# A change to a kernel

A Trainium2 kernel in Tile for eight cores. Each change is traced through the code before it is run; then its result is given, and at the end why.

## The inputs

From the reference program:

~~~python
D_MODEL = 1024
BATCH = 1
SEQ = 1024
DEPTH = 2
D_MIX = D_MODEL
GLA_HEADS = 4
GLA_WIDTH = D_MIX // 2
GLA_DV = GLA_WIDTH // GLA_HEADS
GLA_DK = GLA_DV // 2
GLA_LOWRANK = 16
GLA_TAU = 16.0
GLA_CHUNK = 64
DIL_HEADS = 4
DIL_WIDTH = D_MIX - GLA_WIDTH
DIL_HD = DIL_WIDTH // DIL_HEADS
DIL_PATTERNS = ((128, 1), (512, 4), (2048, 16))
ROPE_THETA = 10000.0
EPS = 1e-6
IN_SIZES = (GLA_HEADS * GLA_DK, GLA_HEADS * GLA_DK, GLA_WIDTH, GLA_WIDTH, GLA_LOWRANK,
            DIL_WIDTH, DIL_WIDTH, DIL_WIDTH, DIL_WIDTH)
IN_COLS = sum(IN_SIZES)
kernel_name = "hybrid_gla_dilated_parallel_heads"
_drawn_inputs = setup_float32
def setup_float32(seed: int = 0) -> dict:
    key = jax.random.key(0)
    ks = jax.random.split(key, 14)
    f = jnp.float32
    nrm = lambda k, shape, s: jax.random.normal(k, shape, f) * s
    return {
        "x": nrm(ks[0], (BATCH, SEQ, D_MODEL), 1.0),
        "c": nrm(ks[1], (BATCH, D_MODEL), 1.0),
        "w_ada": nrm(ks[2], (DEPTH, D_MODEL, 3 * D_MODEL), D_MODEL ** -0.5),
        "b_ada": nrm(ks[3], (DEPTH, 3 * D_MODEL), 0.02),
        "g_pre": 1.0 + nrm(ks[4], (DEPTH, D_MODEL), 0.02),
        "w_in": nrm(ks[5], (DEPTH, D_MODEL, IN_COLS), D_MODEL ** -0.5),
        "w_gate_up": nrm(ks[6], (DEPTH, GLA_LOWRANK, GLA_HEADS * GLA_DK), GLA_LOWRANK ** -0.5),
        "b_gate_up": nrm(ks[7], (DEPTH, GLA_HEADS * GLA_DK), 0.1),
        "g_gla": 1.0 + nrm(ks[8], (DEPTH, GLA_WIDTH), 0.02),
        "g_dil": 1.0 + nrm(ks[9], (DEPTH, DIL_WIDTH), 0.02),
        "w_out": nrm(ks[10], (DEPTH, D_MIX, D_MODEL), D_MIX ** -0.5),
        "g_post": 1.0 + nrm(ks[11], (DEPTH, D_MODEL), 0.02),
    }
def setup_float32(seed=0):
    import zlib
    import numpy as np
    out = dict(_drawn_inputs(seed))
    spreads = {}
    factors = {'g_gla': 4.886, 'g_dil': 5.12, 'g_post': 3.809}
    for name, (base, spread) in spreads.items():
        noise = np.random.default_rng([zlib.crc32(name.encode()), seed]).standard_normal(out[name].shape)
        drawn = base * np.exp(spread * noise) if base else spread * noise
        out[name] = __import__('jax').numpy.asarray(drawn.astype(out[name].dtype))
    for name, factor in factors.items():
        out[name] = (out[name] * factor).astype(out[name].dtype)
    return out
def setup_inputs():
    return {k: jnp.asarray(v).astype(jnp.bfloat16) for k, v in setup_float32(0).items()}
~~~

## The kernel

This version passes the check below.

~~~python
import contextlib
import numpy as np
import ml_dtypes
import concourse.bass as bass
from concourse import mybir
from concourse.libnrt import PhysicalAddress
from concourse.replica_groups import get_dma_mask_from_physical, get_hbm_peer, logical_to_physical_core_id
BF = mybir.dt.bfloat16
F32 = mybir.dt.float32
ACT = mybir.ActivationFunctionType
ALU = mybir.AluOpType
AX = mybir.AxisListType
GROUPS = [list(range(8))]
EPS = 1e-6
NEG = -1e30
def input_shard_spec():
    r8 = ("core_a", "core_b", "hbm")
    return {
        "x": (None, r8, None),
        "w_ada": (None, None, r8),
        "b_ada": (None, r8),
    }
def make_tables():
    n = np.arange(128)
    u, tm = n // 64, n % 64
    same = u[:, None] == u[None, :]
    le = tm[:, None] <= tm[None, :]
    tb = (same & le) / 16.0
    te = (same & ~le) / 16.0
    ind = np.stack([(u == 0), (u == 1)], 1) / 16.0
    amask = (same & le).astype(np.float32)
    ident = np.eye(128)
    rot = np.zeros((128, 128))
    for m in range(64):
        rot[m + 64, m] = -1.0
        rot[m, m + 64] = 1.0
    ones = np.ones((128, 128))
    mean = np.full((128, 128), 1.0 / 128.0)
    q = np.arange(128)[:, None]
    k = np.arange(128)[None, :]
    own_add, own_c = [], []
    for dl in (3, 2, 1, 0):
        d = 128 * dl + q - k
        c = ((d >= 0) & (d <= 64)).astype(int) + ((d >= 0) & (d <= 256) & (d % 2 == 0)) + ((d >= 0) & (d % 8 == 0))
        own_add.append(np.where(c > 0, 0.0, NEG))
        own_c.append(c.T.astype(np.float32))
    own_c += [np.ones((128, 128)), np.ones((128, 128))]
    oth = []
    for s in range(2):
        row = []
        for dl in (1, 0):
            dist = 2 * (128 * dl + q - k) + 2 * s - 1
            row.append(np.where((dist >= 0) & (dist <= 128), 0.0, NEG))
        oth.append(np.concatenate(own_add + row, 1))
    cst = np.concatenate([tb, -tb, te, ind, amask, ident, rot, ones, mean] + own_c, 1)
    f = 10000.0 ** (-np.arange(0, 128, 2, dtype=np.float64) / 128.0)
    cs = np.zeros((2, 128, 1024))
    for par in range(2):
        ang = np.concatenate([f, f])[:, None] * (2 * np.arange(512) + par)[None, :]
        cs[par, :, :512] = np.cos(ang)
        cs[par, :, 512:] = np.sin(ang)
    b = ml_dtypes.bfloat16
    return cst.astype(b), np.stack(oth, 0).astype(b), cs.astype(b)
O_TB, O_NB, O_TE, O_IND = 0, 128, 256, 384
O_AM = 386
O_ID = O_AM + 128
O_ROT = O_ID + 128
O_ONE = O_ROT + 128
O_MEAN = O_ONE + 128
O_C = O_MEAN + 128
O_END = O_C + 768
def kernel(tc, ins, outs):
    nc = tc.nc
    x_d, out_d = ins["x"], outs[0]
    cst_np, oth_np, cs_np = make_tables()
    idn_d = nc.inline_tensor(np.eye(128).astype(ml_dtypes.bfloat16), name="idn_tab")
    cst_d = nc.inline_tensor(cst_np, name="cst_tab")
    oth_d = nc.inline_tensor(oth_np, name="oth_tab")
    cs_d = nc.inline_tensor(cs_np, name="cs_tab")
    flag_d = nc.inline_tensor(np.stack([np.zeros((128, 1)), np.ones((128, 1))]).astype(np.float32), name="flag_tab")
    pid = nc.partition_id()
    s_ = pid % 2
    h_ = pid // 2
    half_ = pid // 4
    with contextlib.ExitStack() as es:
        es.enter_context(tc.manual_schedule(engines={mybir.EngineType.PE, mybir.EngineType.SP}))
        es.enter_context(nc.allow_low_precision("bf16 compute"))
        es.enter_context(nc.allow_non_contiguous_dma("small vectors"))
        P1 = es.enter_context(tc.sbuf_pool(name="p1", bufs=1))
        P2 = es.enter_context(tc.sbuf_pool(name="p2", bufs=1))
        P3 = es.enter_context(tc.sbuf_pool(name="p3", bufs=2))
        PB = es.enter_context(tc.psum_pool(name="pb", bufs=2))
        PS = es.enter_context(tc.psum_pool(name="ps", bufs=4))
        def ps(dt=F32):
            return PS.tile([128, 512 if dt == F32 else 1024], dt, name="bank")
        def ps2():
            return PB.tile([128, 1024], F32, name="wide")
        nc.scalar.preload_act_table_set("natural_log_exp_and_others")
        modT = [P1.tile([128, 8, 3], F32, name=f"modT{l}") for l in range(2)]
        hP = [[P1.tile([128, 2, 8, 128], BF, name=f"hP{l}_{i}") for i in range(4)] for l in range(2)]
        stR = [P1.tile([64, 8, 128], BF, name=f"stR{l}") for l in range(2)]
        rg = [P1.tile([128, 8, 128], BF, name=f"rg{l}") for l in range(2)]
        rd = [P1.tile([128, 8, 64], BF, name=f"rd{l}") for l in range(2)]
        kX = [P1.tile([128, 512], BF, name=f"kX{l}") for l in range(2)]
        vX = [P1.tile([128, 4, 128], BF, name=f"vX{l}") for l in range(2)]
        fin = [P1.tile([128, 7, 256], BF, name=f"fin{i}") for i in range(4)]
        for i in range(4):
            nc.gpsimd.memset(fin[i][:].rearrange("p r f -> p (r f)").bitcast(F32), 0.0)
        shared = [t[:] for t in (modT + hP[0] + hP[1] + stR + rg + rd + fin + kX + vX)]
        xb = P1.tile([128, 1024], BF, name="xb")
        vecC = P1.tile([8, 128], BF, name="vecC")
        vecA = P1.tile([22, 128], BF, name="vecA")
        vecB = P1.tile([20, 128], BF, name="vecB")
        idn = P1.tile([128, 128], BF, name="idn")
        wa = [P1.tile([128, 8, 384], BF, name=f"wa{l}", tag="wa") for l in range(2)]
        cst = P1.tile([128, O_END], BF, name="cst")
        csr = P1.tile([128, 1024], BF, name="csr")
        mk = P1.tile([128, 768], BF, name="mk")
        flag = P1.tile([128, 1], F32, name="flag")
        W = [{nm: P1.tile([128, 8, 320 if nm == "G" else 128], BF, name=f"W{nm}{l}") for nm in "GKQzZV"} for l in range(2)]
        wlr = [P1.tile([128, 8, 16], BF, name=f"wlr{l}") for l in range(2)]
        wup = [P1.tile([16, 64], BF, name=f"wup{l}") for l in range(2)]
        bgz = [P1.tile([128, 64], BF, name=f"bgz{l}") for l in range(2)]
        wo = [[P1.tile([128, 4, 1024], BF, name=f"wo{l}_{i}", tag=f"wo{i}") for i in range(2)] for l in range(2)]
        gate_t = [P1.tile([128, 4], BF, name=f"gate_t{l}") for l in range(5)]
        epst = P1.tile([128, 1], F32, name="epst")
        nc.vector.memset(epst[:], EPS)
        warm = P1.tile([128, 512], BF, name="warm")
        nc.vector.memset(warm[:], 0.0)
        zero8 = P1.tile([64, 8], F32, name="zero8")
        nc.vector.memset(zero8[:], 0.0)
        dd = P1.tile([64, 9], F32, name="dd")
        nc.vector.memset(dd[:, 0:1], 1.0)
        for l in range(2):
            nc.vector.memset(bgz[l][:], 0.0)
        SEG = {"q": (0, 64), "k": (256, 64), "v": (512, 128), "z": (1024, 128),
               "K": (2064, 128), "Q": (1552, 128), "V": (2576, 128), "Z": (3088, 128)}
        GOFF = {"q": 0, "k": 64, "v": 192}
        def load_seg(eng, l, names):
            wv = ins["w_in"][l].rearrange("(k p) c -> p k c", p=128)
            for nm in names:
                off, n = SEG[nm]
                dst = W[l]["G"][:, :, GOFF[nm]:GOFF[nm] + n] if nm in GOFF else W[l][nm][:]
                eng.dma_start(out=dst, in_=wv[:, :, bass.ds(h_ * n + off, n)])
        def load_lr(eng, l):
            wv = ins["w_in"][l].rearrange("(k p) c -> p k c", p=128)
            eng.dma_start(out=wlr[l][:], in_=wv[:, :, 1536:1552])
            eng.dma_start(out=wup[l][:], in_=ins["w_gate_up"][l][:, bass.ds(h_ * 64, 64)])
            eng.dma_start(out=bgz[l][0:1, :], in_=ins["b_gate_up"][l:l + 1, bass.ds(h_ * 64, 64)])
        nc.sync.dma_start(out=xb[:], in_=x_d[0])
        nc.scalar.dma_start(out=idn[:], in_=idn_d[:, :])
        nc.scalar.dma_start(out=wa[0][:], in_=ins["w_ada"][0].rearrange("(k p) c -> p k c", p=128))
        nc.sync.dma_start(out=vecC[:], in_=ins["c"][0].rearrange("(k p) -> k p", p=128))
        nc.sync.dma_start(out=vecA[0:16, :], in_=ins["g_pre"].rearrange("l (k p) -> (l k) p", p=128))
        nc.sync.dma_start(out=vecA[16:22, :], in_=ins["b_ada"].rearrange("l (k p) -> (l k) p", p=128))
        load_lr(nc.sync, 0)
        load_seg(nc.sync, 0, "qkv")
        nc.sync.dma_start(out=vecB[0:16, :], in_=ins["g_post"].rearrange("l (k p) -> (l k) p", p=128))
        nc.sync.dma_start(out=vecB[16:18, :], in_=ins["g_gla"][:, bass.ds(h_ * 128, 128)])
        nc.sync.dma_start(out=vecB[18:20, :], in_=ins["g_dil"][:, bass.ds(h_ * 128, 128)])
        def after(dst, src):
            nc.vector.tensor_copy(dst, src)
        def late_loads(src):
            after(W[0]["K"][0:1, 0, 0:4], src)
            load_seg(nc.sync, 0, "K")
            nc.sync.dma_start(out=cst[:, 0:O_C], in_=cst_d[:, 0:O_C])
            load_seg(nc.sync, 0, "Q")
            nc.sync.dma_start(out=csr[:], in_=cs_d[bass.ds(s_, 1), :, :].rearrange("a p n -> p (a n)"))
            nc.sync.dma_start(out=flag[:], in_=flag_d[bass.ds(s_, 1), :, :].rearrange("a p n -> p (a n)"))
            load_seg(nc.sync, 0, "VzZ")
            nc.sync.dma_start(out=mk[:], in_=oth_d[bass.ds(s_, 1), :, :].rearrange("a p n -> p (a n)"))
            nc.sync.dma_start(out=cst[:, O_C:O_END], in_=cst_d[:, O_C:O_END])
            load_wo(0, 0)
        def gate(i, src):
            nc.sync.dma_start(out=gate_t[i][0:src.shape[0], :], in_=src)
        def load_wo(l, hf):
            e = slice(4 * hf, 4 * hf + 4)
            nc.sync.dma_start(out=wo[l][hf][:], in_=ins["w_out"][l].rearrange("(k p) c -> p k c", p=128)[:, e, :])
        ident = idn[:]
        om = P1.tile([128, 256], BF, name="om")
        nc.vector.memset(om[:, 0:128], 1.0)
        nc.vector.memset(om[:, 128:256], 1.0 / 128.0)
        onesm = om[:, 0:128]
        meanm = om[:, 128:256]
        cc = es.enter_context(tc.collective(replica_groups=GROUPS, shared_outs=shared, sems=24))
        sems = list(cc.sems)
        def bcast(dst, src, **kw):
            sem = sems.pop(0)
            inc = cc.remote_dma_broadcast_einops(dst, src, remote_sem=sem, **kw)
            cc.wait_inc(sem, inc, acquire=[dst])
        def to_partner(dst, src):
            sem = sems.pop(0)
            for arm in tc.SwitchCoreId([mybir.EngineType.Pool], n=128):
                peer = get_hbm_peer(arm.pa)
                cc.remote_dma(dst, src, remote_sem=sem, pid=peer.peer_pid, routing_id=peer.peer_routing_id,
                              dma_engine_mask=peer.peer_dma_mask)
            cc.wait_inc(sem, 16, acquire=[dst])
        def rstd_of(ss, n, name):
            t = P2.tile([128, 1], F32, name=name + "_a")
            nc.scalar.activation(t[:], ss, ACT.Ln, scale=1.0 / n, bias=epst[:])
            o = P2.tile([128, 1], F32, name=name + "_b")
            nc.scalar.activation(o[:], t[:], ACT.Exp, scale=-0.5)
            return o
        cT = P1.tile([128, 8], F32, name="cT")
        VT = P1.tile([128, 50], F32, name="VT")
        sc = P1.tile([128, 8], BF, name="c_s")
        def cond_vector():
            pv0 = ps(BF)
            nc.tensor.transpose(pv0[:, 0:8], vecC[:], idn[0:8, 0:8])
            nc.vector.tensor_copy(cT[:], pv0[:, 0:8])
            pv2 = ps(BF)
            nc.tensor.transpose(pv2[:, 0:22], vecA[:], idn[0:22, 0:22])
            e = P1.tile([128, 8], F32, name="c_e")
            nc.scalar.activation(e[:], cT[:], ACT.Exp, scale=-1.0)
            nc.scalar.activation(e[:], e[:], ACT.Ln, bias=1.0)
            r = P1.tile([128, 8], F32, name="c_r")
            nc.scalar.activation(r[:], e[:], ACT.Exp, scale=-1.0)
            nc.vector.tensor_tensor(sc[:], cT[:], r[:], ALU.mult)
            nc.vector.tensor_copy(VT[:, 8:30], pv2[:, 0:22])
        def vec_late():
            pv1 = ps(BF)
            nc.tensor.transpose(pv1[:, 0:20], vecB[:], idn[0:20, 0:20])
            nc.vector.tensor_copy(VT[:, 30:50], pv1[:, 0:20])
        mods = {}
        def mod_mine(l):
            pm = ps()
            for m in range(3):
                for k in range(8):
                    nc.tensor.matmul(pm[:, m:m + 1], wa[l][:, k, m * 128:(m + 1) * 128], sc[:, k:k + 1],
                                     start=(k == 0), stop=(k == 7))
            mm = P1.tile([128, 3], F32, name=f"mod_mine{l}")
            nc.vector.tensor_tensor(mm[:], pm[:, 0:3], VT[:, 24 + 3 * l:27 + 3 * l], ALU.add)
            bcast(modT[l][:], mm[:], repeat="R p f -> S p R f")
        def mod_use(l):
            mt = modT[l][:].rearrange("p a b -> p (a b)")
            gs = P1.tile([128, 8], F32, name=f"gs{l}")
            nc.vector.scalar_tensor_tensor(gs[:], mt[:, 8:16], 1.0, VT[:, 8 + 8 * l:16 + 8 * l], ALU.add, ALU.mult)
            ggc = P1.tile([128, 8], BF, name=f"ggc{l}")
            mods[l] = (mt, gs, ggc)
        def gate_bcast(l):
            ggc = mods[l][2]
            ggb = P1.tile([128, 1024], BF, name=f"ggb{l}", tag="ggb")
            for hf in range(2):
                pg = ps()
                for d in range(4):
                    e = hf * 4 + d
                    nc.tensor.matmul(pg[:, d * 128:(d + 1) * 128], ggc[:, e:e + 1].to_broadcast([128, 128]), ident,
                                     start=True, stop=True)
                nc.scalar.copy(ggb[:, hf * 512:(hf + 1) * 512], pg[:])
            return ggb
        def fold_a(l):
            plr = ps(BF)
            for k in range(8):
                nc.tensor.transpose(plr[0:16, k * 128:(k + 1) * 128], wlr[l][:, k, :], ident)
            lrT = P2.tile([16, 1024], BF, name="lrT")
            nc.vector.tensor_copy(lrT[:], plr[0:16, 0:1024])
            return lrT
        def fold_b(l, lrT):
            pwz = ps()
            for k in range(8):
                nc.tensor.matmul(pwz[:, k * 64:(k + 1) * 64], lrT[:, k * 128:(k + 1) * 128], wup[l][:], start=True, stop=True)
            nc.vector.tensor_copy(W[l]["G"][:, :, 128:192], pwz[:].rearrange("p (k c) -> p k c", k=8))
        def turn(parts):
            pt = [ps(), ps()]
            for k in (0, 4, 1, 5, 2, 6, 3, 7):
                c = slice(k * 128, (k + 1) * 128)
                for n, (xbf, dg) in enumerate(parts):
                    nc.tensor.matmul(pt[k // 4][:, (k % 4) * 128:(k % 4 + 1) * 128], xbf[:, c], dg[:],
                                     start=(n == 0), stop=(n == len(parts) - 1))
            return pt
        def send_h(l, pt):
            mt, gs, _ = mods[l]
            hm = P1.tile([128, 4, 2, 128], BF, name=f"hm{l}", tag="hm")
            for i in range(4):
                nc.scalar.activation(hm[:, i, 0, :], pt[0][:, i * 128:(i + 1) * 128], ACT.Identity,
                                     bias=mt[:, i:i + 1], scale=gs[:, i:i + 1])
                k = i + 4
                nc.vector.tensor_scalar(hm[:, i, 1, :], pt[1][:, i * 128:(i + 1) * 128], gs[:, k:k + 1], mt[:, k:k + 1],
                                        ALU.mult, ALU.add)
                bcast(hP[l][i][:], hm[:, i], repeat="R p k f -> S p k R f")
            return hm
        def keep_busy(n, lh=None):
            pw = ps()
            for _ in range(n):
                nc.tensor.matmul(pw[:], ident if lh is None else lh, warm[:], start=True, stop=True)
        def silu_gate(pz, g, name):
            e = P2.tile([128, 512], F32, name="sg_e", tag="sg_e")
            nc.scalar.activation(e[:], pz[:], ACT.Exp, scale=-1.0)
            nc.scalar.activation(e[:], e[:], ACT.Ln, bias=1.0)
            r = P2.tile([128, 512], BF, name="sg_r")
            nc.scalar.activation(r[:], e[:], ACT.Exp, scale=-1.0)
            zg = P2.tile([128, 512], BF, name=name, tag=name)
            nc.vector.scalar_tensor_tensor(zg[:], pz[:], g, r[:], ALU.mult, ALU.mult)
            return zg
        def layer(l, xt, sxx, last, mid, residual, at_state, at_rg, at_rd):
            w = W[l]
            wG = w["G"]
            order = [0, 4, 1, 5, 2, 6, 3, 7]
            def hk(k):
                return hP[l][k % 4][:, k // 4]
            def own(k):
                return hk(k).rearrange("p r (j q) -> p (r j) q", q=2)[:, :, bass.ds(s_, 1)].rearrange("p a q -> p (a q)")
            pg = ps2()
            pgv = pg[:].rearrange("p (t c) -> p t c", t=4)
            gvp = ps()
            pk = ps()
            pq = ps()
            def k_proj(i):
                nc.tensor.matmul(pk[:], w["K"][:, order[i], :], own(order[i]), start=(i == 0), stop=(i == 7))
            def q_proj(i):
                nc.tensor.matmul(pq[:], w["Q"][:, order[i], :], own(order[i]), start=(i == 0), stop=(i == 7))
            for i, k in enumerate(order):
                if l == 1 and i >= 2:
                    k_proj(i - 2)
                    q_proj(i - 2)
                for t in range(4):
                    lh = hk(k)[:, bass.ds(4 * s_ + t, 1), :].rearrange("p a f -> p (a f)")
                    nc.tensor.matmul(pgv[:, t, 0:192], lh, wG[:, k, 0:192], start=(i == 0 and t % 2 == 0), stop=False)
                    nc.tensor.matmul(gvp[:, t * 128:(t + 1) * 128], lh, wG[:, k, 192:320],
                                     start=(i == 0 and t == 0), stop=(i == 7 and t == 3))
            for t in range(4):
                nc.tensor.matmul(pgv[:, t, 128:192], onesm, bgz[l][:], start=False, stop=(t % 2 == 1))
            la_a = P2.tile([128, 4, 64], F32, name="la_a")
            nc.scalar.activation(la_a[:], pgv[:, :, 128:192], ACT.Abs)
            nc.scalar.activation(la_a[:], la_a[:], ACT.Exp, scale=-1.0)
            nc.scalar.activation(la_a[:], la_a[:], ACT.Ln, bias=1.0)
            la = P2.tile([128, 4, 64], BF, name="la")
            nc.vector.scalar_tensor_tensor(la[:], pgv[:, :, 128:192], 0.0, la_a[:], ALU.min, ALU.subtract)
            for i in range(6 if l == 1 else 0, 8):
                k_proj(i)
            kb = P2.tile([128, 512], BF, name="kb")
            nc.scalar.copy(kb[:], pk[:])
            for i in range(6 if l == 1 else 0, 8):
                q_proj(i)
            qb = P2.tile([128, 512], BF, name="qb")
            nc.vector.tensor_copy(qb[:], pq[:])
            def rotate_in(src):
                ra = P3.tile([128, 512], BF, name="ra")
                rc = P3.tile([128, 512], BF, name="rc")
                nc.vector.tensor_tensor(ra[:], src, csr[:, 0:512], ALU.mult)
                nc.vector.tensor_tensor(rc[:], src, csr[:, 512:1024], ALU.mult)
                return ra, rc
            rk0 = rotate_in(kb[:])
            rq = rotate_in(qb[:])
            gv = P2.tile([128, 4, 128], BF, name="gv")
            nc.vector.tensor_copy(gv[:].rearrange("p t c -> p (t c)"), gvp[:])
            nc.vector.tensor_tensor(mods[l][2][:], mods[l][0][:, 16:24], VT[:, 30 + 8 * l:38 + 8 * l], ALU.mult)
            ggb = gate_bcast(l)
            pe = ps2()
            laf = la[:].rearrange("p t c -> p (t c)")
            def decay():
                nc.tensor.matmul(pe[:, 512:768], cst[:, O_TE:O_TE + 128], laf, start=True, stop=True)
                for i, o in enumerate((O_TB, O_NB)):
                    nc.tensor.matmul(pe[:, i * 256:(i + 1) * 256], cst[:, o:o + 128], laf, start=True, stop=True)
                for t in range(4):
                    nc.tensor.matmul(pe[0:64, 768 + 2 * t:770 + 2 * t], la[:, t, :], cst[:, O_IND:O_IND + 2], start=True, stop=True)
            pv_ = ps()
            def v_block(b):
                for i, k in enumerate(order):
                    lh = hk(k)[:, 2 * b:2 * b + 2, :].rearrange("p r (j q) -> p (r j) q", q=2)[:, :, bass.ds(s_, 1)]
                    nc.tensor.matmul(pv_[:, b * 128:(b + 1) * 128], lh.rearrange("p a q -> p (a q)"), w["V"][:, k, :],
                                     start=(i == 0), stop=(i == 7))
            def rotate(rin, name, scale=None):
                ra, rc = rin
                pr = ps()
                nc.tensor.matmul(pr[:], ident, ra[:], start=True, stop=False)
                nc.tensor.matmul(pr[:], cst[:, O_ROT:O_ROT + 128], rc[:], start=False, stop=True)
                o = P2.tile([128, 512], BF, name=name)
                if scale is not None:
                    nc.scalar.mul(o[:], pr[:], scale)
                else:
                    nc.scalar.copy(o[:], pr[:])
                return o
            v_block(0)
            v_block(1)
            decay()
            kO = rotate(rk0, "kO")
            to_partner(kX[l][:], kO[:])
            E = P2.tile([128, 3, 4, 64], F32, name="E")
            nc.scalar.activation(E[:].rearrange("p i t c -> p (i t c)"), pe[:, 0:768], ACT.Exp)
            nc.scalar.activation(dd[:, 1:9], pe[0:64, 768:776], ACT.Exp)
            kend = P2.tile([128, 4, 64], BF, name="kend")
            nc.vector.tensor_tensor(kend[:], pgv[:, :, 64:128], E[:, 2], ALU.mult)
            qke = P2.tile([128, 4, 2, 64], BF, name="qke")
            nc.vector.tensor_tensor(qke[:], pgv[:, :, 0:128].rearrange("p t (i c) -> p t i c", i=2),
                                    E[:, 0:2].rearrange("p i t c -> p t i c"), ALU.mult)
            v_block(2)
            v_block(3)
            qT = rotate(rq, "qT", 128.0 ** -0.5)
            vr = P2.tile([128, 4, 128], BF, name="vr")
            nc.scalar.copy(vr[:].rearrange("p b f -> p (b f)"), pv_[:])
            to_partner(vX[l][:], vr[:])
            pcs = ps2()
            for n in range(8):
                t, u = n // 2, n % 2
                nc.tensor.matmul(pcs[0:64, u * 512 + t * 128:u * 512 + (t + 1) * 128], kend[64 * u:64 * u + 64, t, :],
                                 gv[64 * u:64 * u + 64, t, :], start=True, stop=True)
            ptq = ps(BF)
            for t in range(4):
                nc.tensor.transpose(ptq[:, t * 128:(t + 1) * 128], qke[:, t].rearrange("p i c -> p (i c)"), ident)
            qeT = P2.tile([64, 512], BF, name="qeT")
            nc.scalar.mul(qeT[:], ptq[0:64, 0:512], 0.125)
            keT = P2.tile([64, 512], BF, name="keT")
            nc.vector.tensor_copy(keT[:], ptq[64:128, 0:512])
            Sf = P2.tile([64, 8, 128], F32, name="Sf", tag="Sf")
            Sb = P2.tile([64, 8, 128], BF, name="Sb")
            def cs_of(n):
                return pcs[0:64, (n % 2) * 512 + (n // 2) * 128:(n % 2) * 512 + (n // 2 + 1) * 128]
            nc.vector.tensor_copy(Sf[:, 0, :], cs_of(0))
            for n in range(1, 8):
                o = Sb[:, 7, :] if n == 7 else Sf[:, n, :]
                nc.vector.scalar_tensor_tensor(o, Sf[:, n - 1, :], dd[:, n + 1:n + 2], cs_of(n), ALU.mult, ALU.add)
            bcast(stR[l][:], Sb[:, 7, :], repeat="R p f -> S p R f")
            at_state()
            nc.gpsimd.tensor_copy(Sb[:, 0:7, :], Sf[:, 0:7, :])
            D = P2.tile([64, 8], F32, name="D")
            nc.vector.tensor_tensor_scan(D[:], dd[:, 0:8], zero8[:], flag[0:64, :], ALU.mult, ALU.add)
            qdT = P2.tile([64, 8, 64], BF, name="qdT")
            nc.gpsimd.tensor_tensor(qdT[:], qeT[:].rearrange("p (n i) -> p n i", n=8),
                                    D[:].unsqueeze(2).to_broadcast([64, 8, 64]), ALU.mult)
            def intra():
                pA = ps()
                for t in range(4):
                    nc.tensor.matmul(pA[:, t * 128:(t + 1) * 128], keT[:, t * 128:(t + 1) * 128], qeT[:, t * 128:(t + 1) * 128], start=True, stop=True)
                return pA
            def scores(b):
                no, nx = 128 * (b + 1), (256 if b else 128)
                sc_ = ps2()
                q_b = qT[:, b * 128:(b + 1) * 128]
                nc.tensor.matmul(sc_[:, 512 - no:512], q_b, kO[:, 0:no], start=True, stop=True)
                nc.tensor.matmul(sc_[:, 768 - nx:768], q_b, kX[l][:, no - nx:no], start=True, stop=True)
                ms = P3.tile([128, 768], F32, name="ms")
                nm = P3.tile([128, 1], F32, name="nm")
                def cols(t):
                    if b:
                        return t[:, 512 - no:768]
                    return t[:, 256:768].rearrange("p (a c) -> p a c", a=2)[:, :, 128:256]
                nc.vector.tensor_tensor_reduce(cols(ms), cols(sc_), cols(mk), -1.0, 1e30, ALU.add, ALU.min, nm[:])
                pr = P3.tile([128, 768], BF, name="prob", bufs=4)
                po_ = pr[:, 0:no + nx]
                nc.scalar.activation(po_ if b else po_.rearrange("p (a c) -> p a c", a=2), cols(ms), ACT.Exp, scale=-1.0, bias=nm[:])
                return pr
            def weigh(b, pr):
                nch = b + 1 + (2 if b else 1)
                pt = ps(BF)
                for j in range(nch):
                    nc.tensor.transpose(pt[:, j * 128:(j + 1) * 128], pr[:, j * 128:(j + 1) * 128], ident)
                pT = P3.tile([128, 768], BF, name="pT", bufs=4)
                c0 = O_C + 128 * (3 - b)
                nc.vector.tensor_tensor(pT[:, 0:nch * 128], pt[:, 0:nch * 128], cst[:, c0:c0 + nch * 128], ALU.mult)
                return pT
            def pv(b, pT, pOD, c):
                nch = b + 1 + (2 if b else 1)
                for j in range(nch):
                    vt = vr[:, j, :] if j <= b else vX[l][:, b - (nch - 1 - j), :]
                    nc.tensor.matmul(pOD[:, c:c + 128], vt, pT[:, j * 128:(j + 1) * 128], start=(j == 0), stop=(j == nch - 1))
                for j in range(nch):
                    nc.tensor.matmul(pOD[:, 256 + c:384 + c], onesm, pT[:, j * 128:(j + 1) * 128], start=(j == 0), stop=(j == nch - 1))
            pr3 = scores(3)
            pzg = ps()
            for i, k in enumerate(order):
                nc.tensor.matmul(pzg[:], w["z"][:, k, :], hk(k)[:, bass.ds(4 * s_, 4), :], start=(i == 0), stop=(i == 7))
            pr2 = scores(2)
            pA = intra()
            AT = P2.tile([128, 4, 128], BF, name="AT")
            nc.vector.tensor_tensor(AT[:], pA[:].rearrange("p (t i) -> p t i", t=4),
                                    cst[:, O_AM:O_AM + 128].unsqueeze(1).to_broadcast([128, 4, 128]), ALU.mult)
            pT3 = weigh(3, pr3)
            zgG = silu_gate(pzg, VT[:, 46 + l:47 + l], "zgG")
            pr1 = scores(1)
            pzd = ps()
            for i, k in enumerate(order):
                nc.tensor.matmul(pzd[:], w["Z"][:, k, :], own(k), start=(i == 0), stop=(i == 7))
            zgD = silu_gate(pzd, VT[:, 48 + l:49 + l], "zgD")
            po = ps()
            for t in range(4):
                nc.tensor.matmul(po[:, t * 128:(t + 1) * 128], gv[:, t, :], AT[:, t, :], start=(t == 0), stop=False)
            for n in range(1, 8):
                nc.tensor.matmul(po[:, n * 64:(n + 1) * 64], Sb[:, n - 1, :], qeT[:, n * 64:(n + 1) * 64], start=False, stop=False)
            nc.tensor.matmul(po[:], stR[l][:, bass.ds(h_ * 2, 1), :].rearrange("p a f -> p (a f)"),
                             qdT[:].rearrange("p n i -> p (n i)"), start=False, stop=True)
            sq = P2.tile([128, 512], BF, name="sq")
            nc.scalar.activation(sq[:], po[:], ACT.Square)
            oz = P2.tile([128, 512], BF, name="oz")
            nc.vector.tensor_tensor(oz[:], po[:], zgG[:], ALU.mult)
            pT2 = weigh(2, pr2)
            pr0 = scores(0)
            pm = ps()
            nc.tensor.matmul(pm[:], meanm, sq[:], start=True, stop=True)
            rl = P2.tile([128, 512], F32, name="rl", tag="sg_e")
            nc.scalar.activation(rl[:], pm[:], ACT.Ln, bias=epst[:])
            rr = P2.tile([128, 512], BF, name="rr")
            nc.scalar.activation(rr[:], rl[:], ACT.Exp, scale=-0.5)
            yg = P1.tile([128, 2, 512], BF, name=f"yg{l}", tag="yg")
            nc.vector.tensor_tensor(yg[:, 0, :], oz[:], rr[:], ALU.mult)
            nc.vector.tensor_tensor(yg[:, 1, :], oz[:], rr[:], ALU.mult)
            bcast(rg[l][:], yg[:].rearrange("p a (t f) -> p (a t) f", t=4), rearrange="R p S f -> S p R f")
            at_rg()
            pOD1 = ps()
            pv(3, pT3, pOD1, 128)
            pT1 = weigh(1, pr1)
            pv(2, pT2, pOD1, 0)
            pT0 = weigh(0, pr0)
            rest = mid()
            yd = P1.tile([128, 8, 64], BF, name=f"yd{l}", tag="yd")
            ydf = yd[:].rearrange("p a b -> p (a b)")
            def finish_a(b0, pOD):
                c = slice(b0 * 128, b0 * 128 + 256)
                sqd = P3.tile([128, 2, 256], BF, name="sqd")
                nc.scalar.activation(sqd[:, 0, :], pOD[:, 0:256], ACT.Square)
                nc.scalar.activation(sqd[:, 1, :], pOD[:, 256:512], ACT.Square, scale=EPS ** 0.5)
                ozd = P3.tile([128, 256], BF, name="ozd")
                nc.vector.tensor_tensor(ozd[:], pOD[:, 0:256], zgD[:, c], ALU.mult)
                return sqd, ozd
            def finish_b(b0, fa):
                sqd, ozd = fa
                c = slice(b0 * 128, b0 * 128 + 256)
                pmd = ps()
                nc.tensor.matmul(pmd[:, 0:256], meanm, sqd[:, 0, :], start=True, stop=False)
                nc.tensor.matmul(pmd[:, 0:256], ident, sqd[:, 1, :], start=False, stop=True)
                ed = P3.tile([128, 256], F32, name="ed")
                nc.scalar.activation(ed[:], pmd[:, 0:256], ACT.Ln)
                rzd = P3.tile([128, 256], BF, name="rzd")
                nc.scalar.activation(rzd[:], ed[:], ACT.Exp, scale=-0.5)
                nc.vector.tensor_tensor(ydf[:, c], ozd[:], rzd[:], ALU.mult)
            fa2 = finish_a(2, pOD1)
            pOD0 = ps()
            pv(1, pT1, pOD0, 128)
            pv(0, pT0, pOD0, 0)
            fa0 = finish_a(0, pOD0)
            finish_b(2, fa2)
            CG = ((0, 512), (512, 256), (768, 256))
            po2 = [ps() for _ in CG]
            def out_gla(e):
                lh = rg[l][:, bass.ds(2 * e + half_, 1), :].rearrange("p a f -> p (a f)")
                for g, (c0, n) in enumerate(CG):
                    nc.tensor.matmul(po2[g][:, 0:n], lh, wo[l][0][:, e, c0:c0 + n], start=(e == 0), stop=False)
            finish_b(0, fa0)
            residual()
            if rest:
                rest()
            bcast(rd[l][:], yd[:], rearrange="R p S f -> S p R f")
            at_rd()
            for e in range(4):
                out_gla(e)
            yT = P1.tile([128, 4, 128], BF, name=f"yT{l}", tag="yT")
            for h in range(4):
                nc.vector.tensor_copy(yT[:, h, :].rearrange("p (j q) -> p q j", q=2), rd[l][:, 2 * h:2 * h + 2, :])
            for g, (c0, n) in enumerate(CG):
                for h in range(4):
                    nc.tensor.matmul(po2[g][:, 0:n], yT[:, h, :], wo[l][1][:, h, c0:c0 + n], start=False, stop=(h == 3))
            s2 = P2.tile([128, 3], F32, name="s2")
            su = P2.tile([128, 3], F32, name="su")
            sxu = P2.tile([128, 3], F32, name="sxu")
            uu = P2.tile([128, 1024], F32 if last else BF, name=f"uu{l}", tag="Sf" if last else "uu")
            def act_sq(src, n, acc):
                junk = P3.tile([128, 512], BF, name="junk")
                nc.scalar.activation(junk[:, 0:n], src, ACT.Square, accum_out=acc)
            def cross(g):
                c0, n = CG[g]
                junk = P3.tile([128, 512], BF, name="junk")
                nc.vector.scalar_tensor_tensor(junk[:, 0:n], uu[:, c0:c0 + n], 2.0, xt[:, c0:c0 + n], ALU.mult, ALU.mult,
                                               accum_out=sxu[:, g:g + 1])
            def scaled(g):
                c0, n = CG[g]
                nc.vector.tensor_tensor(uu[:, c0:c0 + n], po2[g][:, 0:n], ggb[:, c0:c0 + n], ALU.mult)
            act_sq(po2[0][:], 512, s2[:, 0:1])
            scaled(0)
            if not last:
                act_sq(uu[:, 0:512], 512, su[:, 0:1])
                cross(0)
            b0 = P2.tile([128, 2], F32, name="post_c")
            nc.vector.tensor_scalar(b0[:, 0:1], s2[:, 0:1], 1.0 / 1024.0, EPS, ALU.mult, ALU.add)
            act_sq(po2[1][:, 0:256], 256, s2[:, 1:2])
            scaled(1)
            act_sq(po2[2][:, 0:256], 256, s2[:, 2:3])
            scaled(2)
            nc.vector.scalar_tensor_tensor(b0[:, 1:2], s2[:, 1:2], 1.0 / 1024.0, b0[:, 0:1], ALU.mult, ALU.add)
            t = P2.tile([128, 1], F32, name="post_a")
            nc.scalar.activation(t[:], s2[:, 2:3], ACT.Ln, scale=1.0 / 1024.0, bias=b0[:, 1:2])
            rs = P1.tile([128, 1], F32, name=f"rs{l}")
            nc.scalar.activation(rs[:], t[:], ACT.Exp, scale=-0.5)
            if last:
                return uu, rs
            act_sq(uu[:, 512:1024], 512, su[:, 1:2])
            for g in (1, 2):
                cross(g)
            keep_busy(5)
            t1 = P2.tile([128, 3], F32, name="t1")
            nc.vector.tensor_scalar(t1[:, 0:1], su[:, 1:2], su[:, 0:1], rs[:], ALU.add, ALU.mult)
            nc.vector.tensor_scalar(t1[:, 1:2], sxu[:, 1:2], sxu[:, 0:1], sxu[:, 2:3], ALU.add, ALU.add)
            nc.vector.tensor_scalar(t1[:, 2:3], t1[:, 0:1], t1[:, 1:2], rs[:], ALU.add, ALU.mult)
            keep_busy(6, uu[:, 512:640])
            t2 = P2.tile([128, 1], F32, name="pre_a")
            nc.scalar.activation(t2[:], t1[:, 2:3], ACT.Ln, scale=1.0 / 1024.0, bias=sxx)
            rs2 = P2.tile([128, 1], F32, name="pre_b")
            nc.scalar.activation(rs2[:], t2[:], ACT.Exp, scale=-0.5)
            dgx = P2.tile([128, 128], BF, name="dg")
            nc.vector.tensor_scalar(dgx[:], ident, rs2[:], None, ALU.mult)
            dgu = P2.tile([128, 128], BF, name="dgu")
            nc.vector.tensor_scalar(dgu[:], ident, rs2[:], rs[:], ALU.mult, ALU.mult)
            mod_use(l + 1)
            send_h(l + 1, turn([(xb, dgx), (uu, dgu)]))
            keep_busy(6)
            return uu, rs
        ss0 = P1.tile([128, 2], F32, name="ss0")
        junk0 = P2.tile([128, 1024], BF, name="junk0", tag="xn")
        nc.scalar.activation(junk0[:, 0:512], xb[:, 0:512], ACT.Square, accum_out=ss0[:, 0:1])
        nc.vector.scalar_tensor_tensor(junk0[:, 512:1024], xb[:, 512:1024], 1.0, xb[:, 512:1024], ALU.mult, ALU.mult,
                                       accum_out=ss0[:, 1:2])
        ss1 = P1.tile([128, 1], F32, name="ss1")
        nc.vector.tensor_tensor(ss1[:], ss0[:, 0:1], ss0[:, 1:2], ALU.add)
        with tc.manual_schedule(engines={mybir.EngineType.DVE, mybir.EngineType.PE, mybir.EngineType.SP}):
            rs0 = rstd_of(ss1[:], 1024.0, "pre")
            sxx = P1.tile([128, 1], F32, name="sxx")
            nc.vector.tensor_scalar(sxx[:], ss1[:], 1.0 / 1024.0, EPS, ALU.mult, ALU.add)
            dg0 = P2.tile([128, 128], BF, name="dg")
            nc.vector.tensor_scalar(dg0[:], ident, rs0[:], None, ALU.mult)
            cond_vector()
            pt0 = turn([(xb, dg0)])
            mod_mine(0)
            mod_use(0)
            hm = send_h(0, pt0)
            late_loads(hm[0:1, 3, 1, 0:4])
            lr0 = fold_a(0)
            fold_b(0, lr0)
            vec_late()
        keep_busy(3)
        def loads_1():
            gate(0, stR[0][:, 7, 0:4])
            load_wo(0, 1)
            nc.sync.dma_start(out=wa[1][:], in_=ins["w_ada"][1].rearrange("(k p) c -> p k c", p=128))
            load_lr(nc.sync, 1)
            load_seg(nc.sync, 1, "qkK")
        def loads_2():
            gate(1, rg[0][:, 7, 0:4])
            load_seg(nc.sync, 1, "v")
        def loads_3():
            gate(2, rd[0][:, 7, 0:4])
            load_seg(nc.sync, 1, "QVzZ")
        def loads_4():
            gate(3, hP[1][3][:, 1, 7, 0:4])
            load_wo(1, 0)
        def loads_5():
            gate(4, stR[1][:, 7, 0:4])
            load_wo(1, 1)
        def mid0():
            lr1 = fold_a(1)
            mod_mine(1)
            def rest():
                fold_b(1, lr1)
            return rest
        uu0, rs_0 = layer(0, xb, sxx[:], False, mid0, lambda: None, loads_1, loads_2, loads_3)
        loads_4()
        x1 = P1.tile([128, 1024], F32, name="x1")
        def residual():
            nc.gpsimd.tensor_tensor(x1[:], uu0[:], rs_0[:].to_broadcast([128, 1024]), ALU.mult)
            nc.gpsimd.tensor_tensor(x1[:], x1[:], xb[:], ALU.add)
        uu1, rs_1 = layer(1, x1, None, True, lambda: None, residual, loads_5, lambda: None, lambda: None)
        xn = P2.tile([128, 1024], BF, name="xn", tag="xn")
        for hf in range(4):
            cs = slice(hf * 256, (hf + 1) * 256)
            nc.vector.scalar_tensor_tensor(xn[:, cs], uu1[:, cs], rs_1[:], x1[:, cs], ALU.mult, ALU.add)
        fsem = [sems.pop(0) for _ in range(4)]
        for arm in tc.SwitchCoreId([mybir.EngineType.Pool], n=128):
            base = arm.logical - arm.logical % 8
            root = PhysicalAddress.from_phys(logical_to_physical_core_id(base, 0), node_id=0)
            if arm.logical == base:
                for hf in range(4):
                    total = 0
                    for r in range(1, 8):
                        src = logical_to_physical_core_id(base + r, 0)
                        total += bin(get_dma_mask_from_physical(src, root.phys)).count("1")
                    cc.wait_inc(fsem[hf], total, acquire=[fin[hf][:]])
            else:
                for hf in range(4):
                    cc.remote_dma(fin[hf][:, arm.logical - base - 1, :], xn[:, hf * 256:(hf + 1) * 256],
                                  remote_sem=fsem[hf], pid=root.pnc, routing_id=root.rid,
                                  dma_engine_mask=get_dma_mask_from_physical(arm.pa.phys, root.phys))
        nc.sync.dma_start(out=out_d[0, 0:128, :], in_=xn[:])
        ov = out_d[0, 128:1024, :].rearrange("(r p) d -> p r d", p=128)
        for hf in range(4):
            eng = nc.sync if hf % 2 == 0 else nc.scalar
            eng.dma_start(out=ov[:, :, hf * 256:(hf + 1) * 256], in_=fin[hf][:])
~~~

## The check

Each version is built for the chip and then run in the instruction-level simulator with its race detector on. The run must end, and the outputs must be finite and agree with the reference within bounds. A version can fail by a data race, a semaphore race, a deadlock, NaN or inf, wrong values, a read of memory that it has not written, or a refusal by the build. The simulator fills memory that was never written with NaN and refuses most reads of bytes that still belong to an earlier tile. Tile gives a tile its slot at its first write; tiles of one tag take their slots in the order in which the code first writes them, while other ready work may be reordered; a deadlock over slots is found when the kernel is built.

## Change 1, to the kernel above

~~~diff
--- before.py
+++ after.py
@@ -131,6 +131,8 @@
         nc.vector.memset(zero8[:], 0.0)
         dd = P1.tile([64, 9], F32, name="dd")
         nc.vector.memset(dd[:, 0:1], 1.0)
+        dz = P1.tile([64, 64, 8], F32, name="dz")
+        nc.gpsimd.memset(dz[:], 0.0)
         for l in range(2):
             nc.vector.memset(bgz[l][:], 0.0)
         SEG = {"q": (0, 64), "k": (256, 64), "v": (512, 128), "z": (1024, 128),
@@ -379,6 +381,7 @@
             E = P2.tile([128, 3, 4, 64], F32, name="E")
             nc.scalar.activation(E[:].rearrange("p i t c -> p (i t c)"), pe[:, 0:768], ACT.Exp)
             nc.scalar.activation(dd[:, 1:9], pe[0:64, 768:776], ACT.Exp)
+            nc.scalar.activation(dz[:, :, 1:8], pe[0:64, 769:776].unsqueeze(1).to_broadcast([64, 64, 7]), ACT.Exp)
             kend = P2.tile([128, 4, 64], BF, name="kend")
             nc.vector.tensor_tensor(kend[:], pgv[:, :, 64:128], E[:, 2], ALU.mult)
             qke = P2.tile([128, 4, 2, 64], BF, name="qke")
@@ -393,8 +396,10 @@
             pcs = ps2()
             for n in range(8):
                 t, u = n // 2, n % 2
-                nc.tensor.matmul(pcs[0:64, u * 512 + t * 128:u * 512 + (t + 1) * 128], kend[64 * u:64 * u + 64, t, :],
-                                 gv[64 * u:64 * u + 64, t, :], start=True, stop=True)
+                for b in range(2):
+                    nc.tensor.matmul(pcs[0:64, b * 512:(b + 1) * 512].rearrange("p (v n) -> p v n", n=8)[:, :, n],
+                                     kend[64 * u:64 * u + 64, t, :], gv[64 * u:64 * u + 64, t, b * 64:(b + 1) * 64],
+                                     start=True, stop=True)
             ptq = ps(BF)
             for t in range(4):
                 nc.tensor.transpose(ptq[:, t * 128:(t + 1) * 128], qke[:, t].rearrange("p i c -> p (i c)"), ident)
@@ -402,17 +407,15 @@
             nc.scalar.mul(qeT[:], ptq[0:64, 0:512], 0.125)
             keT = P2.tile([64, 512], BF, name="keT")
             nc.vector.tensor_copy(keT[:], ptq[64:128, 0:512])
-            Sf = P2.tile([64, 8, 128], F32, name="Sf", tag="Sf")
-            Sb = P2.tile([64, 8, 128], BF, name="Sb")
-            def cs_of(n):
-                return pcs[0:64, (n % 2) * 512 + (n // 2) * 128:(n % 2) * 512 + (n // 2 + 1) * 128]
-            nc.vector.tensor_copy(Sf[:, 0, :], cs_of(0))
-            for n in range(1, 8):
-                o = Sb[:, 7, :] if n == 7 else Sf[:, n, :]
-                nc.vector.scalar_tensor_tensor(o, Sf[:, n - 1, :], dd[:, n + 1:n + 2], cs_of(n), ALU.mult, ALU.add)
-            bcast(stR[l][:], Sb[:, 7, :], repeat="R p f -> S p R f")
+            Sb = P2.tile([64, 1024], BF, name="Sb")
+            for b in range(2):
+                c = slice(b * 512, (b + 1) * 512)
+                nc.vector.tensor_tensor_scan(Sb[:, c], dz[:].rearrange("p v n -> p (v n)"), pcs[0:64, c], 0.0, ALU.mult, ALU.add)
+            Sv = Sb[:].rearrange("p (v n) -> p v n", n=8)
+            st = P1.tile([64, 128], BF, name=f"st{l}")
+            nc.vector.tensor_copy(st[:], Sv[:, :, 7])
+            bcast(stR[l][:], st[:], repeat="R p f -> S p R f")
             at_state()
-            nc.gpsimd.tensor_copy(Sb[:, 0:7, :], Sf[:, 0:7, :])
             D = P2.tile([64, 8], F32, name="D")
             nc.vector.tensor_tensor_scan(D[:], dd[:, 0:8], zero8[:], flag[0:64, :], ALU.mult, ALU.add)
             qdT = P2.tile([64, 8, 64], BF, name="qdT")
@@ -476,7 +479,7 @@
             for t in range(4):
                 nc.tensor.matmul(po[:, t * 128:(t + 1) * 128], gv[:, t, :], AT[:, t, :], start=(t == 0), stop=False)
             for n in range(1, 8):
-                nc.tensor.matmul(po[:, n * 64:(n + 1) * 64], Sb[:, n - 1, :], qeT[:, n * 64:(n + 1) * 64], start=False, stop=False)
+                nc.tensor.matmul(po[:, n * 64:(n + 1) * 64], Sv[:, :, n - 1], qeT[:, n * 64:(n + 1) * 64], start=False, stop=False)
             nc.tensor.matmul(po[:], stR[l][:, bass.ds(h_ * 2, 1), :].rearrange("p a f -> p (a f)"),
                              qdT[:].rearrange("p n i -> p (n i)"), start=False, stop=True)
             sq = P2.tile([128, 512], BF, name="sq")
@@ -552,7 +555,7 @@
             s2 = P2.tile([128, 3], F32, name="s2")
             su = P2.tile([128, 3], F32, name="su")
             sxu = P2.tile([128, 3], F32, name="sxu")
-            uu = P2.tile([128, 1024], F32 if last else BF, name=f"uu{l}", tag="Sf" if last else "uu")
+            uu = P2.tile([128, 1024], F32 if last else BF, name=f"uu{l}", tag="uuL" if last else "uu")
             def act_sq(src, n, acc):
                 junk = P3.tile([128, 512], BF, name="junk")
                 nc.scalar.activation(junk[:, 0:n], src, ACT.Square, accum_out=acc)
~~~

### Trace

1. The diff, hunk by hunk.
 - New `dz`, `[64, 64, 8]` fp32 in P1 (2048 B per partition), zeroed by GpSimd.
 - New ScalarE Exp from `pe[0:64, 769:776]`, broadcast over 64 rows, into `dz[:, :, 1:8]`.
 - The `pcs` loop now issues 16 matmuls instead of 8, with 64 output columns of step 8. The bank index is now `b`, where it was `u`.
 - `Sf`, `cs_of` and the GpSimd copy go. `Sb` becomes `[64, 1024]` BF, filled by two scans. `st{l}` (256 B, P1) is the broadcast source.
 - The `po` loop reads `Sv[:, :, n - 1]`.
 - The last layer's `uu` moves from tag `Sf` to tag `uuL`.

2. Space. Is there room for `dz` and two `st` tiles? Rounding each tile up to 32 B, P1 before the change sums to 141024 B. Its large parts are hP 32768, W 30720, wo 16384, fin 14336, wa 6144, x1 4096 and cst 3616. P2 sums to 37664 and P3 to 30784, for a total of 209472. The change adds 2048 + 512; `uuL` at 4096 replaces `Sf` at 4096, and `Sb` stays 2048. The new total is 212032. The Trainium skill's SBUF page gives about 208 KiB usable, about 212,800 B. It fits by about 800 B as counted.

3. `dz` contents. Column 768+n of `pe` holds the sum for chunk n = 2t+u, and the old recurrence used `dd[:, n + 1]` = exp(column 768+n). The new line puts columns 769..775 at n = 1..7, seven columns for seven places. n = 0 keeps the memset zero, and nothing else writes it. All 64×8 elements are written before the scan. In layer 1 the Exp rewrites n = 1..7 after layer 0's scans read them; that is a write-after-read on a tracked tile.

4. Scan values. Flat order is (v, n). At n = 0 the state is 0·state + cs_0, which resets for each v. At n = 1 it is exp(769)·S_0 + cs_1, and at n = 7 it is exp(775)·S_6 + cs_7, the same as the removed loop. Bank b=1 starts at v = 64, flat 512, and `Sv` indexes (b·64+v)·8+n, which agrees. Operands are `dz` in SBUF and `pcs` in PSUM, so one PSUM input and one SBUF tensor input. Output is BF under `allow_low_precision`. The old intermediate states were also rounded to BF in the copy to `Sb`.

5. Consumers. `st` is written from `Sv[:, :, 7]` and broadcast; each layer has its own `st`, so no slot is reused. The `po` matmul takes `Sv[:, :, n - 1]` as stationary operand: 64 partitions, 128 columns, step 8, inside the -1,023..1,024 range that still keeps fast weight load. n = 1 reads state 0 and n = 7 reads state 6, as before. The removed GpSimd copy took only its own ordering; the PE now depends on the scans directly.

6. `pcs` columns and bits. `pcs` is `ps2()`, two banks. In bank b, matmul n writes columns n, n+8, ..., n+504: 64 columns, `v` of `gv[..., b*64:(b+1)*64]`. Does `start=True` eight times in one bank harm the earlier columns? It clears bits and not data, and no matmul here accumulates, so all 512 columns survive. Values are right if the writes do not meet.

7. Row tiles. Which part of the array does each matmul use? The operands are `kend[64 * u:64 * u + 64, t, :]` and `gv[64 * u:64 * u + 64, t, ...]`: K = 64, M = 64, starting at partition 0 for u = 0 and partition 64 for u = 1. These are row tiles (0,0) and (64,0), and both write PSUM partitions 0..63, quadrants 0 and 1.
 - Old: n=0 (u=0) went to bank 0, n=1 (u=1) to bank 1, n=2 to bank 0, n=7 to bank 1. Each bank saw only one row tile, because the bank offset was `u * 512`.
 - New: n=0 b=0 row 0 → bank 0; n=0 b=1 row 0 → bank 1; n=1 b=0 row 64 → bank 0; n=1 b=1 row 64 → bank 1; mid-loop, n=4 is row 0 and n=5 row 64, both in both banks; n=7 ends row 64 in both.
 So each bank × quadrant is now written by both row tiles.

8. Is there an order between those writes? All 16 are on the PE queue with no accumulation chain, and their columns are disjoint. Queue order starts and completes matmuls in program order, but the Trainium skill's TensorE page says matmuls on different row groups run concurrently, about 4 ns apart. Its PSUM page says different row tiles cannot access one PSUM bank at the same time, that software must synchronise them, and that two such writes into one bank × quadrant raise a collision or give silently wrong sums. One matmul lies between n=0 b=0 and n=1 b=0, and n=0 b=1 directly precedes n=1 b=0; neither is a completion wait. Tile gives two TensorE instructions queue order only, which does not suffice across row tiles. Nothing in the loop closes this.

9. Could another place already do the same? `keT`, `qeT`, `Sb`, `qdT` and `stR` all start at partition 0, and `la`, `gv` with `AT`, and the projections use K = 128. The old `pcs` loop was the only place with operands at partition 64, and it kept the two row tiles in separate banks.

10. Remaining: `uu` under `uuL` is written only in layer 1 and has its own slot, so the tag adds no wait. Exp with a step-0 PSUM input is a plain read pattern. Both close.

11. Weighing. The space margin is thin but positive, and the arithmetic is right. The one fault is unordered writes of one PSUM bank × quadrant from row tiles 0 and 64, present in both layers on every schedule. It should be reported at the `pcs` loop of layer 0 as a PSUM bank conflict, before any output is compared. The forecast is a race; the remaining doubt is whether the detector models row tiles.

Verdict before the run: it fails with a data race (chance of passing: 17 in 100).

### Result

The version failed with a data race.

~~~text
concourse.bass_interp.WorkerRaceCondition: Worker process crashed during simulation: 1 (exit code 1), 2 (exit code 1), 3 (exit code 1), 4 (exit code 1), 5 (exit code 1), 6 (exit code 1), 7 (exit code 1), 8 (exit code 1)
Worker 1 raised bass_rust.PsumBankConflict: PSUM bank conflict (core 0): PE WRITE(wide_792) and the earlier PE WRITE(wide_792) both use PSUM bank 2, partitions 0-31, and nothing orders them: the earlier instruction is PE instruction #380 and engine PE is only synchronized with PE instructions through #342. PSUM collision: two Tensor Engine matmuls from different row tiles (stationary operands at SBUF partitions 0 and 64, tiling mode 64x64) write the same PSUM bank quadrant (partitions 0-63 and 0-63) without ordering. The PE array runs different row tiles of one tiling mode concurrently; on trn [cut]
Prior Instruction I-793 :  PE Matmult wait:S[Activation_88]>=20 out=[dt.float32@wide_792_set:[[1024, 64], [8, 64]]] in=[dt.bfloat16@gv_455_set:[[512, 64], [1, 64]], dt.bfloat16@kend_635_set:[[256, 64], [1, 64]]] start_tensor_calc=True stop_tensor_calc=True tile_size=(64, 64) tile_position=(0, 0) ldweights=False  layer=timed_kernel
Current Instruction I-795 :  PE Matmult out=[dt.float32@wide_792_set+1:[[1024, 64], [8, 64]]] in=[dt.bfloat16@gv_455_set+32768:[[512, 64], [1, 64]], dt.bfloat16@kend_635_set+16384:[[256, 64], [1, 64]]] start_tensor_calc=True stop_tensor_calc=True tile_size=(64, 64) tile_position=(64, 0) ldweights=False  layer=timed_kernel
Prior Instruction Traceback:
File "kernel.py", line 656, in kernel
uu0, rs_0 = layer(0, xb, sxx[:], False, mid0, lambda: None, loads_1, loads_2, loads_3)
File "kernel.py", line 400, in layer
nc.tensor.matmul(pcs[0:64, b * 512:(b + 1) * 512].rearrange("p (v n) -> p v n", n=8)[:, :, n],
~~~

## Trying a fix

Steps 7 and 8 found it: I-793 (n=0, b=0, row tile 0) and I-795 (n=1, b=0, row tile 64) both write bank 2 of wide_792, unordered. A repair needs one row tile throughout: K = 128, with zeros in the other chunk's half of `kend`.

~~~diff
--- before.py
+++ after.py
@@ -134,4 +134,6 @@
         dz = P1.tile([64, 64, 8], F32, name="dz")
         nc.gpsimd.memset(dz[:], 0.0)
+        kend = P1.tile([128, 4, 2, 64], BF, name="kend")
+        nc.gpsimd.memset(kend[:], 0.0)
         for l in range(2):
             nc.vector.memset(bgz[l][:], 0.0)
@@ -383,6 +385,7 @@
             nc.scalar.activation(dd[:, 1:9], pe[0:64, 768:776], ACT.Exp)
             nc.scalar.activation(dz[:, :, 1:8], pe[0:64, 769:776].unsqueeze(1).to_broadcast([64, 64, 7]), ACT.Exp)
-            kend = P2.tile([128, 4, 64], BF, name="kend")
-            nc.vector.tensor_tensor(kend[:], pgv[:, :, 64:128], E[:, 2], ALU.mult)
+            for u in range(2):
+                hp = slice(64 * u, 64 * u + 64)
+                nc.vector.tensor_tensor(kend[hp, :, u, :], pgv[hp, :, 64:128], E[hp, 2], ALU.mult)
             qke = P2.tile([128, 4, 2, 64], BF, name="qke")
             nc.vector.tensor_tensor(qke[:], pgv[:, :, 0:128].rearrange("p t (i c) -> p t i c", i=2),
@@ -399,5 +402,5 @@
                 for b in range(2):
                     nc.tensor.matmul(pcs[0:64, b * 512:(b + 1) * 512].rearrange("p (v n) -> p v n", n=8)[:, :, n],
-                                     kend[64 * u:64 * u + 64, t, :], gv[64 * u:64 * u + 64, t, b * 64:(b + 1) * 64],
+                                     kend[:, t, u, :], gv[:, t, b * 64:(b + 1) * 64],
                                      start=True, stop=True)
             ptq = ps(BF)
~~~

All 16 matmuls now start at partition 0 with K = 128, so queue order suffices. The unwritten half of each `kend` slice stays zero through both layers and adds exact zeros, as `gv` is finite. `kend` grows from 512 to 1024 B, taking the total from 212032 to 212544 of about 212,800. The step-8 operands and the scans from PSUM have not yet been judged by a finished run, so some doubt remains. Chance of passing: 83 in 100.

The patched version passed the check.

The pass confirms that the message's fault is gone and that the interleaved layout and the scans give values within bounds; no hunk was tested alone, and the patched version was not run on a chip. "A repair needs one row tile throughout" is false: a bank for each row tile also cures. The patch cures the fault and keeps the change, for 512 more bytes, a split product and contractions half over zeros.

## Why change 1 failed

The Trainium skill's PSUM page states the deciding rule: different row tiles may not access one bank at the same time, and software must order them. In the kernel before the change, the output offset `u * 512` followed the row tile, so each had its own bank.

The hazard is real on trn2: for writes from two row tiles of one tiling mode into one bank and quadrant that page measured error 1004 from 4 fp32 columns per matmul, and each matmul here writes 64. This kernel was not run on a chip.

The trace in hindsight. Steps 7 and 8 together decided the case, and the pair that step 8 named, n=0 b=0 with n=1 b=0, is the pair in the message. Recounted from the code, P1 141024, P2 37664 and P3 30784 sum to 209472, then 212032, leaving about 800 bytes; the 16 matmuls, columns 769 to 775 and step 9's claim about operands at partition 64 also hold. The result settles step 11's doubt: the detector does model row tiles. The failing run did not test the scan arithmetic of steps 3 and 4; the patched version keeps it and its outputs agree with the reference within bounds.

To carry over. When a change re-maps matmul outputs over PSUM banks, list for each bank and quadrant the start partitions of the stationary operands that write it; two different row tiles of one tiling mode there need an ordering beyond the PE queue, separate banks or quadrants, or one row tile for all of them, which a full-height contraction gives.
